# Ordering of PSUM and buffer reuse at the end of the attention pair loops, and new scratch for the differential head norm

A Trainium2 kernel in raw Bass, reviewed for correctness before it was run.

## The reference

~~~python
import math
import jax, jax.numpy as jnp
from jax import lax
import numpy as np
D_MODEL = 1024
BATCH = 1
SEQ = 1024
DEPTH = 2
DEC_BATCH = 1
DEC_SEQ = 32
PAST_LEN = 256
CHUNK = 64
QBLOCK = 128
HEAD_DIM = 64
N_RET = 6
N_FOX = 6
N_DIFF = 6
DIFF_QK = HEAD_DIM // 2
RET_W = N_RET * HEAD_DIM
FOX_W = N_FOX * HEAD_DIM
DIFF_W = N_DIFF * HEAD_DIM
MIX_W = RET_W + FOX_W + DIFF_W
IN_W = 4 * RET_W + 3 * FOX_W + N_FOX + 3 * DIFF_W
D_FF = 4 * D_MODEL
ROPE_THETA = 10000.0
EPS = 1e-6
FORGET_BIAS = 3.0
kernel_name = 'hybrid_streaming_encoder_step'
def _split_points():
    sizes = [RET_W] * 4 + [FOX_W] * 3 + [N_FOX] + [DIFF_W] * 3
    return [int(s) for s in np.cumsum(sizes)[:-1]]
def _rmsnorm(x, g):
    xf = x.astype(jnp.float32)
    y = xf * lax.rsqrt(jnp.mean(xf * xf, axis=-1, keepdims=True) + EPS)
    return (y * g.astype(jnp.float32)).astype(x.dtype)
def _group_norm(x, g, b):
    B, L = x.shape[0], x.shape[1]
    xf = x.astype(jnp.float32)
    mu = jnp.mean(xf, axis=-1, keepdims=True)
    xc = xf - mu
    y = (xc * lax.rsqrt(jnp.mean(xc * xc, axis=-1, keepdims=True) + EPS)).reshape(B, L, -1)
    return (y * g.astype(jnp.float32) + b.astype(jnp.float32)).astype(x.dtype)
def _head_rmsnorm(x, g):
    B, L = x.shape[0], x.shape[1]
    xf = x.astype(jnp.float32)
    y = (xf * lax.rsqrt(jnp.mean(xf * xf, axis=-1, keepdims=True) + EPS)).reshape(B, L, -1)
    return (y * g.astype(jnp.float32)).astype(x.dtype)
def _rope(x, pos):
    half = x.shape[-1] // 2
    inv = ROPE_THETA ** (-jnp.arange(half, dtype=jnp.float32) / half)
    ang = pos.astype(jnp.float32)[:, None] * inv[None, :]
    shp = (1, x.shape[1]) + (1,) * (x.ndim - 3) + (half,)
    cos = jnp.cos(ang).reshape(shp)
    sin = jnp.sin(ang).reshape(shp)
    xf = x.astype(jnp.float32)
    x1, x2 = xf[..., :half], xf[..., half:]
    return jnp.concatenate([x1 * cos - x2 * sin, x1 * sin + x2 * cos], axis=-1).astype(x.dtype)
def _retention(q, k, v, s0):
    B, L, H, dk = q.shape
    C = min(CHUNK, L)
    n = L // C
    log_g = jnp.log1p(-jnp.exp2(-5.0 - jnp.arange(H, dtype=jnp.float32)))
    qc = q.astype(jnp.float32).reshape(B, n, C, H, dk)
    kc = k.astype(jnp.float32).reshape(B, n, C, H, dk) * (dk ** -0.5)
    vc = v.astype(jnp.float32).reshape(B, n, C, H, -1)
    idx = jnp.arange(C, dtype=jnp.float32)
    intra_decay = jnp.exp(log_g[:, None, None] * jnp.abs(idx[:, None] - idx[None, :]))
    scores = jnp.einsum('bnihd,bnjhd->bnhij', qc, kc) * intra_decay
    intra = jnp.einsum('bnhij,bnjhe->bnihe', scores, vc)
    k_w = jnp.exp((C - 1.0 - idx)[:, None] * log_g[None, :])
    u = jnp.einsum('bnjhd,bnjhe->nbhde', kc * k_w[:, :, None], vc)
    chunk_decay = jnp.exp(C * log_g)[:, None, None]
    def step(s, u_c):
        return chunk_decay * s + u_c, s
    s_last, s_before = lax.scan(step, s0.astype(jnp.float32), u)
    q_w = jnp.exp((idx + 1.0)[:, None] * log_g[None, :])
    cross = jnp.einsum('bnihd,nbhde->bnihe', qc * q_w[:, :, None], s_before)
    out = (intra + cross).reshape(B, L, H, -1)
    return out.astype(q.dtype), s_last
def _fox_attention(q, k, v, fq, fk, q_pos, k_pos):
    B, Lq, H, d = q.shape
    qb_len = min(QBLOCK, Lq)
    nb = Lq // qb_len
    scale = d ** -0.5
    q_blocks = q.reshape(B, nb, qb_len, H, d).transpose(1, 0, 2, 3, 4)
    f_blocks = fq.reshape(B, nb, qb_len, H).transpose(1, 0, 2, 3)
    p_blocks = q_pos.reshape(nb, qb_len)
    fk_t = jnp.transpose(fk, (0, 2, 1))[:, :, None, :]
    def block(args):
        qq, fqq, pq = args
        s = jnp.einsum('bqhd,bkhd->bhqk', qq, k, preferred_element_type=jnp.float32) * scale
        s = s + jnp.transpose(fqq, (0, 2, 1))[:, :, :, None] - fk_t
        mask = k_pos[None, :] <= pq[:, None]
        p = jax.nn.softmax(jnp.where(mask, s, -jnp.inf), axis=-1)
        return jnp.einsum('bhqk,bkhd->bqhd', p.astype(v.dtype), v)
    out = lax.map(block, (q_blocks, f_blocks, p_blocks))
    return out.transpose(1, 0, 2, 3, 4).reshape(B, Lq, H, d)
def _diff_attention(q, k, v, lam, q_pos, k_pos):
    B, Lq, H, _, dq = q.shape
    qb_len = min(QBLOCK, Lq)
    nb = Lq // qb_len
    scale = dq ** -0.5
    q_blocks = q.reshape(B, nb, qb_len, H, 2, dq).transpose(1, 0, 2, 3, 4, 5)
    p_blocks = q_pos.reshape(nb, qb_len)
    k_chunk = k_pos // CHUNK
    def block(args):
        qq, pq = args
        s = jnp.einsum('bqhcd,bkhcd->cbhqk', qq, k, preferred_element_type=jnp.float32) * scale
        mask = k_chunk[None, :] <= (pq // CHUNK)[:, None]
        p = jax.nn.softmax(jnp.where(mask, s, -jnp.inf), axis=-1)
        a = p[0] - lam * p[1]
        return jnp.einsum('bhqk,bkhd->bqhd', a.astype(v.dtype), v)
    out = lax.map(block, (q_blocks, p_blocks))
    return out.transpose(1, 0, 2, 3, 4).reshape(B, Lq, H, -1)
def _token_mixers(h, pos, k_pos, past, lam_init, w_in, b_forget, ret_norm_g, ret_norm_b,
                  lam_q1, lam_k1, lam_q2, lam_k2, diff_norm_g):
    B, L, _ = h.shape
    proj = h @ w_in
    rq, rk, rv, rg, fq, fk, fv, ff, dq, dk, dv = jnp.split(proj, _split_points(), axis=-1)
    rq = _rope(rq.reshape(B, L, N_RET, HEAD_DIM), pos)
    rk = _rope(rk.reshape(B, L, N_RET, HEAD_DIM), pos)
    rv = rv.reshape(B, L, N_RET, HEAD_DIM)
    fq = fq.reshape(B, L, N_FOX, HEAD_DIM)
    fk = fk.reshape(B, L, N_FOX, HEAD_DIM)
    fv = fv.reshape(B, L, N_FOX, HEAD_DIM)
    logf = jax.nn.log_sigmoid(ff.astype(jnp.float32) + b_forget.astype(jnp.float32))
    dq = _rope(dq.reshape(B, L, N_DIFF, 2, DIFF_QK), pos)
    dk = _rope(dk.reshape(B, L, N_DIFF, 2, DIFF_QK), pos).reshape(B, L, N_DIFF, HEAD_DIM)
    dv = dv.reshape(B, L, N_DIFF, HEAD_DIM)
    if past is None:
        s0 = jnp.zeros((B, N_RET, HEAD_DIM, HEAD_DIM), jnp.float32)
        fk_all, fv_all, logf_all, dk_all, dv_all = fk, fv, logf, dk, dv
    else:
        pfk, pfv, plogf, pdk, pdv, s0 = past
        fk_all = jnp.concatenate([pfk.astype(fk.dtype), fk], axis=1)
        fv_all = jnp.concatenate([pfv.astype(fv.dtype), fv], axis=1)
        logf_all = jnp.concatenate([plogf.astype(jnp.float32), logf], axis=1)
        dk_all = jnp.concatenate([pdk.astype(dk.dtype), dk], axis=1)
        dv_all = jnp.concatenate([pdv.astype(dv.dtype), dv], axis=1)
    r_out, s_new = _retention(rq, rk, rv, s0)
    r_out = jax.nn.silu(rg) * _group_norm(r_out, ret_norm_g, ret_norm_b)
    f_cum = jnp.cumsum(logf_all, axis=1)
    f_out = _fox_attention(fq, fk_all, fv_all, f_cum[:, -L:], f_cum, pos, k_pos)
    lq1, lk1 = lam_q1.astype(jnp.float32), lam_k1.astype(jnp.float32)
    lq2, lk2 = lam_q2.astype(jnp.float32), lam_k2.astype(jnp.float32)
    lam = jnp.exp(jnp.sum(lq1 * lk1)) - jnp.exp(jnp.sum(lq2 * lk2)) + lam_init
    d_out = _diff_attention(dq, dk_all.reshape(B, -1, N_DIFF, 2, DIFF_QK), dv_all, lam, pos, k_pos)
    d_out = _head_rmsnorm(d_out, diff_norm_g) * (1.0 - lam_init)
    mix = jnp.concatenate([r_out, f_out.reshape(B, L, FOX_W), d_out.astype(r_out.dtype)], axis=-1)
    return mix, (fk, fv, logf, dk, dv, s_new)
def _trunk_layer(x, c, pos, k_pos, past, lam_init, norm1_g, norm2_g, w_ada, b_ada, w_in, b_forget,
                 ret_norm_g, ret_norm_b, lam_q1, lam_k1, lam_q2, lam_k2, diff_norm_g, w_out, w_up, w_down):
    mod = jax.nn.silu(c) @ w_ada + b_ada
    sh1, sc1, g1, sh2, sc2, g2 = jnp.split(mod[:, None, :], 6, axis=-1)
    h = _rmsnorm(x, norm1_g) * (1.0 + sc1) + sh1
    mix, new_state = _token_mixers(h, pos, k_pos, past, lam_init, w_in, b_forget, ret_norm_g, ret_norm_b,
                                   lam_q1, lam_k1, lam_q2, lam_k2, diff_norm_g)
    x = x + g1 * (mix @ w_out)
    h = _rmsnorm(x, norm2_g) * (1.0 + sc2) + sh2
    x = x + g2 * (jnp.square(jax.nn.relu(h @ w_up)) @ w_down)
    return x, new_state
def setup_inputs(seed: int = 0) -> dict:
    key = jax.random.key(seed)
    ks = jax.random.split(key, 32)
    f32 = jnp.float32
    def nrm(k, shape, scale):
        return jax.random.normal(k, shape, f32) * scale
    return {
        'x_prompt': nrm(ks[0], (BATCH, SEQ, D_MODEL), 1.0),
        'x_sample': nrm(ks[1], (DEC_BATCH, DEC_SEQ, D_MODEL), 1.0),
        'cache_fox_k': nrm(ks[2], (DEPTH, DEC_BATCH, PAST_LEN, N_FOX, HEAD_DIM), 1.0),
        'cache_fox_v': nrm(ks[3], (DEPTH, DEC_BATCH, PAST_LEN, N_FOX, HEAD_DIM), 1.0),
        'cache_fox_logf': jax.nn.log_sigmoid(nrm(ks[4], (DEPTH, DEC_BATCH, PAST_LEN, N_FOX), 1.0) + FORGET_BIAS),
        'cache_diff_k': nrm(ks[5], (DEPTH, DEC_BATCH, PAST_LEN, N_DIFF, HEAD_DIM), 1.0),
        'cache_diff_v': nrm(ks[6], (DEPTH, DEC_BATCH, PAST_LEN, N_DIFF, HEAD_DIM), 1.0),
        'state_ret': nrm(ks[7], (DEPTH, DEC_BATCH, N_RET, HEAD_DIM, HEAD_DIM), 0.5),
        'c_prompt': nrm(ks[8], (BATCH, D_MODEL), 1.0),
        'c_sample': nrm(ks[9], (DEC_BATCH, D_MODEL), 1.0),
        'norm1_g': 1.0 + nrm(ks[10], (DEPTH, D_MODEL), 0.05),
        'norm2_g': 1.0 + nrm(ks[11], (DEPTH, D_MODEL), 0.05),
        'w_ada': nrm(ks[12], (DEPTH, D_MODEL, 6 * D_MODEL), D_MODEL ** -0.5),
        'b_ada': nrm(ks[13], (DEPTH, 6 * D_MODEL), 0.02),
        'w_in': nrm(ks[14], (DEPTH, D_MODEL, IN_W), D_MODEL ** -0.5),
        'b_forget': FORGET_BIAS + nrm(ks[15], (DEPTH, N_FOX), 0.1),
        'ret_norm_g': 1.0 + nrm(ks[16], (DEPTH, RET_W), 0.05),
        'ret_norm_b': nrm(ks[17], (DEPTH, RET_W), 0.02),
        'lam_q1': nrm(ks[18], (DEPTH, DIFF_QK), 0.1),
        'lam_k1': nrm(ks[19], (DEPTH, DIFF_QK), 0.1),
        'lam_q2': nrm(ks[20], (DEPTH, DIFF_QK), 0.1),
        'lam_k2': nrm(ks[21], (DEPTH, DIFF_QK), 0.1),
        'diff_norm_g': 1.0 + nrm(ks[22], (DEPTH, DIFF_W), 0.05),
        'w_out': nrm(ks[23], (DEPTH, MIX_W, D_MODEL), MIX_W ** -0.5),
        'w_up': nrm(ks[24], (DEPTH, D_MODEL, D_FF), D_MODEL ** -0.5),
        'w_down': nrm(ks[25], (DEPTH, D_FF, D_MODEL), D_FF ** -0.5),
        'final_g': 1.0 + nrm(ks[26], (D_MODEL,), 0.05),
    }
def reference(x_prompt, x_sample, cache_fox_k, cache_fox_v, cache_fox_logf, cache_diff_k, cache_diff_v,
              state_ret, c_prompt, c_sample, norm1_g, norm2_g, w_ada, b_ada, w_in, b_forget,
              ret_norm_g, ret_norm_b, lam_q1, lam_k1, lam_q2, lam_k2, diff_norm_g, w_out, w_up, w_down,
              final_g):
    lp = x_prompt.shape[1]
    ls = x_sample.shape[1]
    past_len = cache_fox_k.shape[2]
    p_pos = jnp.arange(lp, dtype=jnp.int32)
    s_pos = past_len + jnp.arange(ls, dtype=jnp.int32)
    s_kpos = jnp.arange(past_len + ls, dtype=jnp.int32)
    xp, xs = x_prompt, x_sample
    p_new, s_new = [], []
    for li in range(DEPTH):
        lam_init = 0.8 - 0.6 * math.exp(-0.3 * li)
        layer_w = (norm1_g[li], norm2_g[li], w_ada[li], b_ada[li], w_in[li], b_forget[li],
                   ret_norm_g[li], ret_norm_b[li], lam_q1[li], lam_k1[li], lam_q2[li], lam_k2[li],
                   diff_norm_g[li], w_out[li], w_up[li], w_down[li])
        xp, ps = _trunk_layer(xp, c_prompt, p_pos, p_pos, None, lam_init, *layer_w)
        past = (cache_fox_k[li], cache_fox_v[li], cache_fox_logf[li], cache_diff_k[li], cache_diff_v[li],
                state_ret[li])
        xs, ss = _trunk_layer(xs, c_sample, s_pos, s_kpos, past, lam_init, *layer_w)
        p_new.append(ps)
        s_new.append(ss)
    y_prompt = _rmsnorm(xp, final_g)
    y_sample = _rmsnorm(xs, final_g)
    p_fox_k = jnp.stack([s[0] for s in p_new])
    p_fox_v = jnp.stack([s[1] for s in p_new])
    p_fox_logf = jnp.stack([s[2] for s in p_new])
    p_diff_k = jnp.stack([s[3] for s in p_new])
    p_diff_v = jnp.stack([s[4] for s in p_new])
    p_ret_state = jnp.stack([s[5] for s in p_new])
    s_fox_k = jnp.stack([s[0] for s in s_new])
    s_fox_v = jnp.stack([s[1] for s in s_new])
    s_fox_logf = jnp.stack([s[2] for s in s_new])
    s_diff_k = jnp.stack([s[3] for s in s_new])
    s_diff_v = jnp.stack([s[4] for s in s_new])
    s_ret_state = jnp.stack([s[5] for s in s_new])
    return (y_prompt, y_sample, p_fox_k, p_fox_v, p_fox_logf, p_diff_k, p_diff_v, p_ret_state,
            s_fox_k, s_fox_v, s_fox_logf, s_diff_k, s_diff_v, s_ret_state)
_drawn_inputs = setup_inputs
def setup_inputs(seed=0):
    import zlib
    import numpy as np
    out = dict(_drawn_inputs(seed))
    spreads = {}
    factors = {'cache_fox_logf': 12.008,
     'ret_norm_g': 3.54,
     'ret_norm_b': 8.0,
     'lam_q1': 3.147,
     'lam_q2': 2.898,
     'lam_k2': 5.83,
     'diff_norm_g': 2.706}
    for name, (base, spread) in spreads.items():
        noise = np.random.default_rng([zlib.crc32(name.encode()), seed]).standard_normal(out[name].shape)
        drawn = base * np.exp(spread * noise) if base else spread * noise
        out[name] = __import__('jax').numpy.asarray(drawn.astype(out[name].dtype))
    for name, factor in factors.items():
        out[name] = (out[name] * factor).astype(out[name].dtype)
    return out
~~~

## The kernel before

This version failed with a data race:

~~~text
PsumBankConflict: PSUM bank conflict (core 0): PE WRITE(ps) and the earlier DVE READ(ps) both use PSUM bank 6, partitions 64-95, and nothing orders them: the earlier instruction is DVE instruction #623 and engine PE is only synchronized with DVE instructions through #622. Two engines may not access one 2048-byte PSUM bank within the same 32-partition quadrant at the same time, reads included and whether or not their bytes overlap (here partitions 64-127 on DVE and 0-127 on PE): the bank is one single-ported RAM per partition and the hardware does not arbitrate. On trn2 the NEFF runs to completion and NRT reports TRAINIUM_NC_ERROR_TYPE_PSUM_COLLISION (NRT_EXEC_COMPLETED_WITH_ERR, code 1004), a colliding read can return corrupted data and a colliding Activation or DVE write is mostly dropped; measured for every pairing of a PE write, an Activation read or write and a DVE read or write in one block, clean across quadrants and across banks. Order the two with a semaphore wait, or put them on different banks. (neuron-cc's scheduler fences such pairs, in a pass concourse does not run; Tile serializes the accesses to each PSUM bank.)
Prior Instruction I-8415 : DVE TensorTensor wait:S[m1_inverse]>=R[DVE_tmp_8412] out=[dt.float32@qT_101_set+68096:[[1056, 64], [1, 512]]] in=[dt.float32@ps_set+265216:[[4096, 64], [1, 512]], dt.float32@qT_101_set+68096:[[1056, 64], [1, 512]]] op=AluOpType.mult  update:S[m1_blocked]++1
[cut]
~~~

Parts that the change does not touch are left out, as marked.

~~~python
import numpy as np
import concourse.bass as bass
import concourse.mybir as mybir
D, FF, L = 1024, 4096, 2
TP, TS, PAST, CHUNK = 1024, 32, 256, 64
T = TP + TS
KB = D // 128
HD, PAIRS = 64, 3
GW = 352
GROUPS = T // GW
QT = 9
NKEY = T + PAST
UNIT = 1024
UNITS = [4, 3, 3]
OUT_UNITS = 4
MLP_CHUNKS, FB = 8, 4
PAIR_BASE = [0, 16, 29]
OUT_BASE = [12, 25, 38]
MLP_BASE = 42
NU = MLP_BASE + 8 * MLP_CHUNKS
ADA_UNITS, ADA_SLOTS = 48, 6
EPS = 1e-6
NEG = -1e30
PHASES = 11
PRIME = 3
# ... lines 26 to 41 left out
PRODUCTS = key_products()
NP = len(PRODUCTS)
BLOCK_END = [i for i, p in enumerate(PRODUCTS) if p[8]]
COMPONENTS = [0, 2, 4]
STEPS = [0, 13, 11]
STEPS_AT = {5: [0, 1], 6: [2, 3], 7: [4], 8: [5], 9: [6], 10: [7], 11: [8], 14: [9, 10]}
# ... lines 48 to 64 left out
def build(nc, I, O):
    F32, F32R, BF = mybir.dt.float32, mybir.dt.float32r, mybir.dt.bfloat16
    ALU, ACT, AX = mybir.AluOpType, mybir.ActivationFunctionType, mybir.AxisListType
# ... lines 68 to 89 left out
    sel_pair = sb("sel_pair", [128, 2, 32], BF)
    head_mean = sb("head_mean", [128, 128])
    rope_r = sb("rope_r", [128, QT, 2, 32])
    rope_d = sb("rope_d", [128, QT, 2, 16])
# ... lines 94 to 103 left out
    final_g = sb("final_g", [128, KB])
    vec = sb("vec", [128, 3, 3])
    bias_f = sb("bias_f", [6, 1])
    lam_v = sb("lam_v", [128, 4, 32])
# ... lines 108 to 118 left out
    region_a = place[0]
    mix_hi, e = at("mix_hi", [128, PAIRS * T], F32R, region_a)
    mix_lo, region_b = at("mix_lo", [128, PAIRS * T], F32R, e)
    mod_row, _ = at("mod_row", [2, 512], F32, region_a)
    act_hi, e = at("act_hi", [128, FB * T], F32R, region_a)
    act_lo, e = at("act_lo", [128, FB * T], F32R, e)
    relu_b, e = at("relu_b", [128, 2, GW], F32, e)
    sq_b, mlp_end = at("sq_b", [128, 2, GW], F32, e)
    ada_w, _ = at("ada_w", [128, ADA_SLOTS, UNIT], F32, mlp_end)
    sq, e = at("sq", [128, 2, GW], F32, region_b)
    tn, e = at("tn", [128, 2, GW], F32, e)
    rb, e = at("rb", [128, 2, GW], F32, e)
    assert e <= mlp_end
    kT, e = at("kT", [128, NKEY], F32, region_b)
    qT, e = at("qT", [128, T], F32, e)
    v_tok, e = at("v_tok", [128, 11, 3, HD], F32, e)
    pT, _ = at("pT", [128, 2, 512], F32, e)
    qk_tok, e = at("qk_tok", [128, 2, 256], F32, e)
    rope_tmp, e = at("rope_tmp", [128, 512], F32, e)
    own = e
    o_tok, e = at("o_tok", [128, QT, 128], F32, own)
    gate, e = at("gate", [128, T], F32, e)
    states, e = at("states", [128, 19, HD], F32, e)
    s_mix, e = at("s_mix", [128, 2, 128], F32, e)
    decay, e = at("decay", [128, 2, 128], F32, e)
    sq_r, _ = at("sq_r", [128, QT * 128], F32, e)
    stack_k, stack_q = [None, None], [None, None]
    sq_d, _ = at("sq_d", [128, T], F32, own)
    rstd_d, _ = at("rstd_d", [128, T], F32, own + 4 * NKEY)
    e = own
    for z in range(2):
        stack_k[z], e = at(f"stack_k{z}", [128, NKEY], F32R, e)
        stack_q[z], e = at(f"stack_q{z}", [128, T], F32R, e)
    cum_bf, _ = at("cum_bf", [128, NKEY], BF, e)
    v_flat = v_tok[:].rearrange("p t y d -> p t (y d)")
    fz, e = at("fz", [6, T], F32, region_b)
    fe, e = at("fe", [6, T], F32, e)
    cum, e = at("cum", [6, NKEY], F32, e)
    cum_mid, e = at("cum_mid", [6, NKEY], BF, e)
    tri, e = at("tri", [128, 128 + 512], F32, e)
    lf_tok, e = at("lf_tok", [128, 11, 6], F32, e)
    wf_raw, e = at("wf_raw", [128, 176], F32, e)
    wf_hi, e = at("wf_hi", [128, 176], F32R, e)
    wf_lo, e = at("wf_lo", [128, 176], F32R, e)
    assert e <= own + 2 * 4 * (NKEY + T)
    ps = nc.alloc_psum_tensor("ps", [128, 8, 512], F32)
    psf = ps[:].rearrange("p b c -> p (b c)")
    def S(name):
        return nc.alloc_semaphore(name)
    passed, const_in, layer_in, act_self, dve_self, pool_hi = S("passed"), S("const_in"), S("layer_in"), S("act_self"), S("dve_self"), S("pool_hi")
    act_done, dve_done = S("act_done"), S("dve_done")
    ada_in = [S(f"ada_in{i}") for i in range(ADA_SLOTS)]
    raw_in = [S("raw_in0"), S("raw_in1")]
    ada_used, raw_used, w_ready, w_used = S("ada_used"), S("raw_used"), S("w_ready"), S("w_used")
    cond_exp, cond_ready = S("cond_exp"), S("cond_ready")
    mod_ps, mod_rowed, mod_turned, mod_kept = S("mod_ps"), S("mod_rowed"), S("mod_turned"), S("mod_kept")
# ... lines 175 to 184 left out
    M = []
    for m in range(3):
        names = ["proj", "qk_kept", "v_kept", "turned", "qkT_kept", "o_ps", "o_kept", "stat", "rstd", "normed",
                 "mix_turned", "mix_hi_kept", "mix_lo_kept", "kv_out", "cache_k", "cache_v"]
        names += [["u_ps", "state_kept", "s_ps", "s_kept", "gate_ps", "gate_exp", "gate_kept", "y_pre", "y_gated",
                   "decay_in", "state_in", "state_out"],
                  ["step", "step_used", "k_high", "q_high", "copies", "low", "parts", "st", "exped", "pv", "inverse",
                   "blocked", "framed", "sel_kept"],
                  ["step", "step_used", "k_high", "q_high", "copies", "low", "parts", "st", "exped", "pv", "inverse",
                   "blocked", "framed", "squared", "ms", "rstd_kept", "scaled"]][m]
        M.append({n: S(f"m{m}_{n}") for n in names})
    def head_of(m, a):
        return a if m == 1 else a // 2
    CONSTS = [(ident[:], "c_ident"), (mean_of[:], "c_mean"), (ident_bf[:], "c_ident_bf"), (mask_bf[:], "c_mask"),
              (sel[:], "c_sel"), (head_mean[:], "c_head_mean"), (rope_r[:], "c_rope_r"), (rope_d[:], "c_rope_d"), (kw_t[:], "c_kw"), (qw_t[:], "c_qw"),
              (cd_t[:], "c_cd"), (consts[:], "c_consts"), (final_g[:], "final_g"), (x[:], "x"), (cond[:], "c")]
    LAYER = [(ada_bias[:], "b_ada"), (norm_g[:], "norm_g"), (vec[:], "vec"), (bias_f[:], "b_forget"), (lam_v[:], "lam"),
# ... lines 202 to 204 left out
    def from_layer(name, li):
        src = I[name][ds(li, 1)]
        dims = "abcdef"[:len(src.shape) - 1]
        return src.rearrange(f"o {' '.join(dims)} -> (o {dims[0]}) {' '.join(dims[1:])}")
    def pair_ap(a, n):
        src = a[ds(n, 1)]
        dims = "abcdef"[:len(src.shape) - 1]
        return src.rearrange(f"o {' '.join(dims)} -> (o {dims[0]}) {' '.join(dims[1:])}")
# ... lines 213 to 215 left out
    PASSES = [(w_hi, 0), (w_lo, 0), (w_hi, 1)]
    with nc.Block() as block:
# ... lines 218 to 264 left out
        def _(pe):
# ... lines 266 to 354 left out
            def retention(s, n, ub):
# ... lines 356 to 364 left out
                def scores(i):
# ... lines 366 to 370 left out
                    mm(ps[0:r, 4 + i % 2, 0:r], kT[64 * h:64 * h + 64, 128 * t:128 * t + r],
                       qT[64 * h:64 * h + 64, 128 * t:128 * t + r], start=True, stop=True).then_inc(s["s_ps"], 1)
                scores(0)
                for i in range(18):
# ... lines 375 to 405 left out
            def attention(m, s, n):
                NC, NS = COMPONENTS[m], STEPS[m]
# ... lines 408 to 418 left out
                def step(a, k):
# ... lines 420 to 428 left out
                    if k < 0:
                        settle(pe)
                        for c0, w in ((0, 512), (512, 512)) if k == -2 else ((1024, NKEY - 1024),):
                            last = mm(ps[64:96, bank + c0 % 1024 // 512, 0:w], sel_pair[0:96, a, :], cum_bf[0:96, c0:c0 + w],
                                      start=True, stop=True)
                    elif k < 9:
                        r = rows(k)
# ... lines 436 to 439 left out
                        for b in range((nk + 511) // 512):
                            w = min(512, nk - 512 * b)
                            diagonal = (k // 4 == b and k < 8) or (k == 8 and m == 1)
                            todo = operands(a, False)
                            for y, (sk, sq_, rk) in enumerate(todo):
                                last = mm(ps[0:r, bank + b, 0:w], sq_[0:rk, 128 * k:128 * k + r],
                                          sk[0:rk, k0 + 512 * b:k0 + 512 * b + w], start=(y == 0),
                                          stop=(y == len(todo) - 1 and not diagonal), skip_group_check=True)
                            if diagonal:
                                d0 = 128 * (k % 4) if k < 8 else 0
                                last = mm(ps[0:r, bank + b, d0:d0 + r], ident_bf[0:r, 0:r], mask_bf[0:r, m - 1, 0:r],
                                          start=False, stop=True, skip_group_check=True)
                    else:
                        pe.wait_ge(s["parts"], n * NC + (a + 1))
                        settle(pe)
                        for t in range(8) if k == 9 else (8,):
                            r = rows(t)
                            c0 = 128 * (t % 8)
                            last = mm(ps[96:98, bank + c0 // 512, c0 % 512:c0 % 512 + r], nm_parts[0:r, t, :],
                                      ident[0:r, 0:r], start=True, stop=True, skip_group_check=True)
                    last.then_inc(s["step"], 1)
                def score(a, i):
# ... lines 462 to 468 left out
                    diagonal = diagonal and not (qb == 2 and m == 2)
                    todo = operands(a, True)
                    for y, (sk, sq_, rk) in enumerate(todo):
                        last = mm(ps[0:kr, 4 + g % 2, 0:w], sk[0:rk, k0:k0 + kr], sq_[0:rk, q0:q0 + w], start=(y == 0),
                                  stop=(y == len(todo) - 1 and not diagonal), skip_group_check=True)
                    if diagonal:
                        r = min(kr, w)
                        last = mm(ps[0:r, 4 + g % 2, 0:r], mask_bf[0:r, m - 1, 0:r], ident_bf[0:r, 0:r],
                                  start=False, stop=True, skip_group_check=True)
                    last.then_inc(s["st"], 1)
                def weigh(a, i):
                    qb, q0, w, k0, kr, vt, diagonal, first, end = PRODUCTS[i]
                    g, o, h = a * NP + i, 3 * a + qb, head_of(m, a)
                    if first and o >= 2:
                        pe.wait_ge(s["blocked"], n * (NC * 3) + (o - 1))
                    pe.wait_ge(s["exped"], n * (NC * NP) + (g + 1))
                    settle(pe)
                    c0 = q0 - (512 * qb if qb < 2 else TP)
                    mm(ps[:, 6 + o % 2, c0:c0 + w], v_flat[0:kr, vt, HD * h:HD * h + 128], pT[0:kr, g % 2, 0:w],
                       start=first, stop=end, skip_group_check=True).then_inc(s["pv"], 1)
                if m == 2:
                    for k in range(NS):
                        step(0, k)
                for a in range(NC):
                    if m == 1:
                        for k in range(NS):
                            step(a, k)
                    score(a, 0)
                    for i in range(NP):
                        if i + 1 < NP:
                            score(a, i + 1)
                        if m == 2 and a + 1 < NC:
                            for k in STEPS_AT.get(i, ()):
                                step(a + 1, k)
                        weigh(a, i)
                if m == 2:
                    for g in range(GROUPS):
                        pe.wait_ge(s["squared"], n * 3 + (g + 1))
                        mm(ps[:, g, 0:GW], head_mean[:], sq_d[:, g * GW:(g + 1) * GW], start=True,
                           stop=True).then_inc(s["ms"], 1)
            def out_proj(m, li):
                begin(pe, li, [3, 6, 8][m])
                c = li * 3 + m
                settle(pe)
                with pe.Fori(0, 2) as r:
                    for s in range(2):
                        pe.wait_ge(w_ready, li * NU + r * 2 + (OUT_BASE[m] + s + 1))
                        for o in range(2):
                            for g in range(GROUPS):
                                i = (s * 2 + o) * 3 + g
                                pe.wait_ge(out_kept, c * 24 + r * 12 + (i - 6 + 1 + 6))
                                for k in range(3):
                                    for w, low in PASSES:
                                        last = mm(ps[:, i % 6, 0:GW], w[:, s, k * 256 + o * 128:k * 256 + o * 128 + 128],
                                                  (mix_lo if low else mix_hi)[:, k * T + g * GW:k * T + (g + 1) * GW],
                                                  start=(k == 0 and w is w_hi and not low), stop=(k == 2 and low == 1))
                                last.then_inc(out_ps, 1)
                        pe.wait_ge(out_ps, c * 24 + r * 12 + ((s * 2 + 2) * 3))
                        pe.sem_inc(w_used, 1)
            def forget(li):
                begin(pe, li, 4)
                pe.wait_ge(f_wsplit, li + 1)
                for g in range(GROUPS):
                    for k in range(KB):
                        for w, low in ((wf_hi, 0), (wf_lo, 0), (wf_hi, 1)):
                            last = mm(ps[:, g, 0:GW], w[:, 6 * k:6 * k + 128],
                                      (h_lo if low else h_hi)[:, k * T + g * GW:k * T + (g + 1) * GW],
                                      start=(k == 0 and w is wf_hi and not low), stop=(k == KB - 1 and low == 1))
# ... lines 537 to 545 left out
                for b in range(2):
                    for t in range(4 * b + 4):
                        c0 = max(128 * t, 512 * b)
                        w = 512 * (b + 1) - c0
                        u0 = 0 if 128 * t >= 512 * b else 128
                        mm(ps[0:6, 4 + b, c0 - 512 * b:512], lf_tok[:, t, :], tri[:, u0:u0 + w], start=(t == 0),
                           stop=(t == 4 * b + 3), skip_group_check=True)
                mm(ps[0:6, 6, 0:288], lf_tok[:, 9, :], tri[:, 0:288], start=True, stop=False, skip_group_check=True)
                mm(ps[0:6, 6, 128:288], lf_tok[:, 10, :], tri[:, 0:160], start=False, stop=False, skip_group_check=True)
                mm(ps[0:6, 6, 256:288], lf_tok[0:TS, 8, :], tri[0:TS, 0:TS], start=False, stop=True,
                   skip_group_check=True).then_inc(f_cum, 1)
            def mlp(li):
                begin(pe, li, 10)
                settle(pe)
                with pe.Fori(0, MLP_CHUNKS) as f:
                    n = li * MLP_CHUNKS + f
                    ub = li * NU + f * 8 + MLP_BASE
                    for b in range(FB):
                        pe.wait_ge(w_ready, ub + (b + 1))
                        for g in range(GROUPS):
# ... lines 566 to 570 left out
                            for k in range(KB):
                                for w, low in PASSES:
                                    last = mm(ps[:, i % 6, 0:GW], w[:, b % 2, k * 128:(k + 1) * 128],
                                              (h_lo if low else h_hi)[:, k * T + g * GW:k * T + (g + 1) * GW],
                                              start=(k == 0 and w is w_hi and not low), stop=(k == KB - 1 and low == 1))
# ... lines 576 to 615 left out
        def _(act):
            own_ = Chain(act, act_self)
            A = nc.scalar.activation
# ... lines 619 to 647 left out
            def squares(c, g):
                for k in range(KB):
                    act.wait_ge(sq_used, c * 24 + (g * KB + k + 1))
                    A(sq[:, k % 2, :], x[:, k * T + g * GW:k * T + (g + 1) * GW], ACT.Square, bias=zero).then_inc(sq_ready, 1)
            def root(c, g):
                act.wait_ge(ms_ready, c * 3 + (g + 1))
# ... lines 654 to 672 left out
            def pairs(m, li):
# ... lines 674 to 686 left out
                with act.Fori(0, PAIRS) as j:
                    n = li * PAIRS + j
                    def turned(t):
                        r, c0 = rows(t), 128 * t
                        act.wait_ge(s["turned"], n * 9 + (t + 1))
                        A(qT[:, c0:c0 + r], ps[:, 4 + t % 2, 0:r], ACT.Copy, scale=scale)
                        A(kT[:, c0:c0 + r], ps[:, 4 + t % 2, 128:128 + r], ACT.Copy).then_inc(s["qkT_kept"], 1)
                    for t in range(QT):
                        r = rows(t)
                        act.wait_ge(s["proj"], n * 9 + (t + 1))
                        if t == 0:
# ... lines 698 to 704 left out
                            else:
                                act.dma_start(kT[:, T:NKEY], pair_ap(I["cache_k"][m - 1], n)).then_inc(s["cache_k"], 16)
                                for h in range(2):
                                    act.dma_start(v_tok[:, 9:11, 2 * h, :], pair_ap(I["cache_v"][m - 1], n)[
# ... lines 709 to 714 left out
                    if m:
                        act.wait_ge(s["qkT_kept"], n * 9 + 9)
                        act.dma_start(pair_ap(O["k"][m - 1], n), kT[:, 0:T]).then_inc(s["kv_out"], 16)
                        act.wait_ge(s["v_kept"], n * 9 + 9)
                        for h in range(2):
# ... lines 720 to 740 left out
                    for i, (bank, c0, w) in enumerate(((4, 0, 512), (5, 512, 512), (3, 1024, 32)) if m == 0 else ()):
                        act.wait_ge(s["mix_turned"], n * 3 + (i + 1))
                        settle(act)
                        if m == 0:
                            A(sq_r[:, c0:c0 + w], ps[:, bank, 0:w], ACT.Identity, bias=vec[:, 1, ds(j, 1)],
                              scale=vec[:, 0, ds(j, 1)]).then_inc(s["y_pre"], 1)
                            act.wait_ge(s["y_gated"], n * 3 + (i + 1))
                            A(mix_hi[:, ds(j * T + c0, w)], sq_r[:, c0:c0 + w], ACT.Copy).then_inc(s["mix_hi_kept"], 1)
                    own_.restart(settle)
                if m:
# ... lines 751 to 754 left out
            def attention(m, s, n, j):
                NC, NS = COMPONENTS[m], STEPS[m]
                def high(a, part):
# ... lines 758 to 767 left out
                    if part == 0:
# ... lines 769 to 771 left out
                        if a == 0:
                            act.wait_ge(s["cache_k"], (n + 1) * 16)
                            act.wait_ge(s["qkT_kept"], n * 9 + 9)
                        A(sk[b:b + w, :], kT[b:b + w, :], ACT.Copy).then_inc(s["k_high"], 1)
                    elif part == 1:
                        A(sq_[b:b + w, :], qT[b:b + w, :], ACT.Copy).then_inc(s["q_high"], 1)
                    elif part == 2:
                        A(twice_k, kT[b:b + w, :], ACT.Copy)
                        last = A(twice_q, qT[b:b + w, :], ACT.Copy)
                        if m == 1 or a < 3:
                            last.then_inc(s["copies"], 1)
                        else:
                            own_.link(last)
                    elif m == 2 and a == 3:
                        A(sk[0:32, :], kT[96:128, :], ACT.Copy)
                        A(sq_[0:32, :], qT[96:128, :], ACT.Copy)
                        act.wait_ge(s["low"], n * NC + (a + 1))
                        A(sk[96:98, :], consts[96:98, 2:3].to_broadcast([2, NKEY]), ACT.Identity,
                          bias=consts[96:98, 3:4]).then_inc(s["copies"], 1)
                def exps(a, i):
                    qb, q0, w, k0, kr, vt, diagonal, first, end = PRODUCTS[i]
                    g = a * NP + i
                    if g >= 2:
                        act.wait_ge(s["pv"], n * (NC * NP) + (g - 1))
                    act.wait_ge(s["st"], n * (NC * NP) + (g + 1))
                    A(pT[0:kr, g % 2, 0:w], ps[0:kr, 4 + g % 2, 0:w], ACT.Exp, bias=zero[0:kr]).then_inc(s["exped"], 1)
                def inverse(a, qb):
                    o, h = 3 * a + qb, head_of(m, a)
                    act.wait_ge(s["pv"], n * (NC * NP) + (a * NP + BLOCK_END[qb] + 1))
                    if m == 2 and a % 2:
                        dst = kT
                        if qb == 0:
                            act.wait_ge(s["kv_out"], (n + 1) * (STORES[m] * 16) + 1)
                    else:
                        dst = qT
                    if qb == 0:
                        act.wait_ge(s["low"], n * NC + min(a + m, NC))
                    c0, w = ((0, 512), (512, 512), (TP, TS))[qb]
                    d = dst[64 * h:64 * h + 64, c0:c0 + w]
                    own_.link(A(d, ps[64 - 64 * h:128 - 64 * h, 6 + o % 2, 0:w], ACT.Ln, bias=zero[0:64]))
                    A(d, d, ACT.Exp, bias=zero[64 * h:64 * h + 64], scale=-1.0).then_inc(s["inverse"], 1)
                for part in range(3):
                    high(0, part)
                for a in range(NC):
                    for i in range(NP):
                        exps(a, i)
                        if m == 2 and a + 1 < NC and 1 <= i <= 4:
                            high(a + 1, i - 1)
                        if i - 1 in BLOCK_END:
                            inverse(a, BLOCK_END.index(i - 1))
                    inverse(a, 2)
                    if m == 1 and a == 0:
                        for part in range(3):
                            high(1, part)
                if m == 2:
                    for g in range(GROUPS):
                        if g == 0:
                            act.wait_ge(s["blocked"], (n + 1) * (NC * 3))
                        A(sq_d[:, g * GW:(g + 1) * GW], qT[:, g * GW:(g + 1) * GW], ACT.Square,
                          bias=zero).then_inc(s["squared"], 1)
                    for g in range(GROUPS):
                        act.wait_ge(s["ms"], n * 3 + (g + 1))
                        r = rstd_d[:, g * GW:(g + 1) * GW]
                        own_.link(A(r, ps[:, g, 0:GW], ACT.Ln, bias=eps))
                        A(r, r, ACT.Exp, bias=zero, scale=-0.5).then_inc(s["rstd_kept"], 1)
                for g in range(GROUPS):
                    if m == 1:
                        act.wait_ge(s["blocked"], (n + 1) * (NC * 3))
                    else:
                        act.wait_ge(s["scaled"], n * 3 + (g + 1))
                    settle(act)
                    A(mix_hi[:, ds(j * T + g * GW, GW)], qT[:, g * GW:(g + 1) * GW],
                      ACT.Copy).then_inc(s["mix_hi_kept"], 1)
            def forget(li):
                begin(act, li, 4)
                act.wait_ge(layer_in, (li + 1) * 16 * len(LAYER))
                act.dma_start(wf_raw[:], from_layer("w_forget", li)).then_inc(f_in, 16)
                act.dma_start(tri[:], I["c_tri"]).then_inc(f_in, 16)
                act.dma_start(lf_tok[:, 9:11, :], from_layer("cache_logf", li)).then_inc(f_in, 16)
                act.wait_ge(f_z, li + 1)
                own_.link(A(fe[:], fe[:], ACT.Exp, bias=zero[0:6], scale=-1.0))
                A(fe[:], fe[:], ACT.Ln, bias=one[0:6]).then_inc(f_ln, 1)
                act.wait_ge(f_log, li + 1)
                act.dma_start(from_layer2(O["logf"], li), fz[:]).then_inc(f_out, 16)
                act.wait_ge(f_out, (li + 1) * 16)
                done()
            def from_layer2(a, li):
                return a[ds(li, 1)].rearrange("o p c -> (o p) c")
            def mlp(li):
                begin(act, li, 10)
                settle(act)
                with act.Fori(0, MLP_CHUNKS) as f:
                    n = li * MLP_CHUNKS + f
                    for b in range(FB):
                        for g in range(GROUPS):
# ... lines 867 to 873 left out
                            act.wait_ge(up_relu, n * 12 + (i + 1))
                            A(act_hi[:, b * T + g * GW:b * T + (g + 1) * GW], relu_b[:, i % 2, :], ACT.Square,
                              bias=zero).then_inc(up_hi, 1)
                done()
# ... lines 878 to 909 left out
        def _(dve):
# ... lines 911 to 922 left out
            link(v.reciprocal(cond_e[:], cond_e[:]))
            v.tensor_tensor(cond[:], cond[:], cond_e[:], ALU.mult).then_inc(cond_ready, 1)
            own_.restart(settle)
            def done():
# ... lines 927 to 981 left out
            def rotate(m, t, bank):
# ... lines 983 to 986 left out
                G = 256 // (2 * half)
# ... lines 988 to 1000 left out
            def pairs(m, li):
# ... lines 1002 to 1010 left out
                with dve.Fori(0, PAIRS) as j:
                    n = li * PAIRS + j
                    if m == 1:
                        v.tensor_copy(sel_pair[:], sel[:, ds(j * 2, 2), :]).then_inc(s["sel_kept"], 1)
                    for t in range(QT):
                        r = rows(t)
# ... lines 1017 to 1039 left out
            def retention(s, n, j):
# ... lines 1041 to 1052 left out
                def decayed(i):
# ... lines 1054 to 1058 left out
                    v.tensor_tensor(s_mix[0:r, i % 2, 0:r], ps[0:r, 4 + i % 2, 0:r], decay[0:r, h, 0:r],
                                    ALU.mult).then_inc(s["s_kept"], 1)
                decayed(0)
                for i in range(18):
# ... lines 1063 to 1067 left out
                    v.tensor_scalar(o_tok[0:r, t, 64 * h:64 * h + 64], ps[0:r, 6 + i % 2, 0:64],
                                    qw_t[0:r, ds(j * 2 + h, 1)], None, ALU.mult).then_inc(s["o_kept"], 1)
            def attention(m, s, n, j):
                NC, NS = COMPONENTS[m], STEPS[m]
                dve.sem_inc(s["framed"], 1)
                def low(a):
# ... lines 1074 to 1085 left out
                    dve.wait_ge(s["q_high"], n * NC + (a + 1))
                    v.tensor_tensor(low_q, qT[b:b + w, :], sq_[b:b + w, :].bitcast(F32), ALU.subtract).then_inc(s["low"], 1)
                def step(a, k):
                    pair = a * NS + k
# ... lines 1090 to 1092 left out
                    if k < 0:
                        c0, w = (0, 1024) if k == -2 else (1024, NKEY - 1024)
                        last = v.tensor_copy(stack_k[1][64:96, c0:c0 + w], src[64:96, 0:w])
                    elif k < 9:
                        r = rows(k)
                        nk = 128 * (k + 1) if k < 8 else TS + PAST
                        last = v.tensor_reduce(nm[0:r, k:k + 1], src[0:r, 0:nk], AX.X, ALU.max, negate=True)
                    else:
                        c0, w = (0, 1024) if k == 9 else (TP, TS)
# ... lines 1102 to 1108 left out
                def block(a, qb):
                    o, h = 3 * a + qb, head_of(m, a)
                    c0, w = ((0, 512), (512, 512), (TP, TS))[qb]
                    dst = (kT if m == 2 and a % 2 else qT)[64 * h:64 * h + 64, c0:c0 + w]
                    y = qT[64 * h:64 * h + 64, c0:c0 + w]
                    dve.wait_ge(s["inverse"], n * (NC * 3) + (o + 1))
                    last = v.tensor_tensor(dst, ps[64 * h:64 * h + 64, 6 + o % 2, 0:w], dst, ALU.mult)
                    if m == 2 and a % 2:
                        link(last)
                        last = v.scalar_tensor_tensor(y, dst, lam_n[64 * h:64 * h + 64], y, ALU.mult, ALU.add)
                    last.then_inc(s["blocked"], 1)
                low(0)
                if m == 2:
# ... lines 1122 to 1140 left out
            def post(m, s, n, j):
                if m == 0:
                    dve.wait_ge(s["o_kept"], n * 18 + 18)
                    o = o_tok[:].rearrange("p t (h d) -> p (t h) d", h=2)
                    sqs = sq_r[:].rearrange("p (a d) -> p a d", d=64)
                    link(v.tensor_reduce(st3[:], o, AX.X, ALU.add))
                    link(v.tensor_scalar(st3[:], st3[:], 1.0 / HD, None, ALU.mult))
                    link(v.tensor_tensor(o, o, st3[:].unsqueeze(2).to_broadcast([128, 18, 64]), ALU.subtract))
                    link(v.tensor_tensor(sqs, o, o, ALU.mult))
                    v.tensor_reduce(st1[:], sqs, AX.X, ALU.add).then_inc(s["stat"], 1)
                    dve.wait_ge(s["rstd"], n + 1)
                    v.tensor_tensor(o, o, st2[:].unsqueeze(2).to_broadcast([128, 18, 64]), ALU.mult).then_inc(s["normed"], 1)
                    for g in range(GROUPS):
                        z = gate[:, g * GW:(g + 1) * GW]
                        dve.wait_ge(s["gate_exp"], n * 3 + (g + 1))
                        own_.mark(v.tensor_tensor(z, z, ps[:, g, 0:GW], ALU.mult))
                    for i, (bank, c0, w) in enumerate(((4, 0, 512), (5, 512, 512), (3, 1024, 32))):
                        y = sq_r[:, c0:c0 + w]
                        dve.wait_ge(s["y_pre"], n * 3 + (i + 1))
                        if i == 0:
                            own_.wait(own_.k)
                        v.tensor_tensor(y, y, gate[:, c0:c0 + w], ALU.mult).then_inc(s["y_gated"], 1)
                        dve.wait_ge(s["mix_hi_kept"], n * 3 + (i + 2))
                        v.tensor_tensor(mix_lo[:, ds(j * T + c0, w)], y, mix_hi[:, ds(j * T + c0, w)].bitcast(F32),
                                        ALU.subtract).then_inc(s["mix_lo_kept"], 1)
                    return
                for g in range(GROUPS):
                    z = qT[:, g * GW:(g + 1) * GW]
                    if m == 2:
                        dve.wait_ge(s["rstd_kept"], n * 3 + (g + 2))
                        v.scalar_tensor_tensor(z, z, vec[:, 2, ds(j, 1)], rstd_d[:, g * GW:(g + 1) * GW], ALU.mult,
                                               ALU.mult).then_inc(s["scaled"], 1)
                    dve.wait_ge(s["mix_hi_kept"], n * 3 + (g + 2))
                    v.tensor_tensor(mix_lo[:, ds(j * T + g * GW, GW)], z, mix_hi[:, ds(j * T + g * GW, GW)].bitcast(F32),
                                    ALU.subtract).then_inc(s["mix_lo_kept"], 1)
            def residual(i, o, g, gain, out_sem):
                for a, b, q in segments(g):
                    xs = x[:, o + a:o + b] if isinstance(o, int) else x[:, ds(o + a, b - a)]
                    gs = gain(q)
                    last = v.scalar_tensor_tensor(xs, ps[:, i % 6, a - g * GW:b - g * GW], gs, xs, ALU.mult, ALU.add)
                last.then_inc(out_sem, 1)
            def out_proj(m, li):
                begin(dve, li, [3, 6, 8][m])
                c = li * 3 + m
                settle(dve)
                with dve.Fori(0, 2) as r:
                    for i in range(12):
                        dve.wait_ge(out_ps, c * 24 + r * 12 + (i + 1))
                        b, g = divmod(i, 3)
                        residual(i, r * (4 * T) + b * T, g, lambda q: mod[:, ds(r * 4 + (16 + b), 1), q], out_kept)
                done()
            def forget(li):
                begin(dve, li, 4)
                dve.wait_ge(f_in, (li + 1) * 48)
                link(v.tensor_copy(wf_hi[:], wf_raw[:]))
                v.tensor_tensor(wf_lo[:], wf_raw[:], wf_hi[:].bitcast(F32), ALU.subtract).then_inc(f_wsplit, 1)
                own_.mark(v.memset(cum_bf[:], 0.0))
                dve.wait_ge(f_ps, li + 1)
                for g in range(GROUPS):
                    last = own_.mark(v.tensor_scalar(fz[:, g * GW:(g + 1) * GW], ps[0:6, g, 0:GW], bias_f[:], None, ALU.add))
                own_.wait(last)
                v.scalar_tensor_tensor(fe[:], fz[:], -1.0, fz[:], ALU.mult, ALU.max).then_inc(f_z, 1)
                dve.wait_ge(f_z, li + 1)
                link(v.tensor_scalar(fz[:], fz[:], 0.0, None, ALU.min))
                dve.wait_ge(f_ln, li + 1)
                v.tensor_tensor(fz[:], fz[:], fe[:], ALU.subtract).then_inc(f_log, 1)
# ... lines 1207 to 1213 left out
                own_.mark(v.tensor_copy(cum[:, TP:T], ps[0:6, 6, PAST:PAST + TS]))
                link(v.tensor_copy(cum[:, T:NKEY], ps[0:6, 6, 0:PAST]))
                link(v.tensor_copy(cum_bf[0:6, :], cum[:]))
                link(v.tensor_tensor(cum[:], cum[:], cum_bf[0:6, :], ALU.subtract))
# ... lines 1218 to 1221 left out
            def mlp(li):
                begin(dve, li, 10)
                settle(dve)
                with dve.Fori(0, MLP_CHUNKS) as f:
                    n = li * MLP_CHUNKS + f
                    for b in range(FB):
                        for g in range(GROUPS):
                            i = b * 3 + g
                            dve.wait_ge(up_relu, n * 12 + (i + 1))
                            v.tensor_tensor(sq_b[:, i % 2, :], relu_b[:, i % 2, :], relu_b[:, i % 2, :],
                                            ALU.mult).then_inc(sq_kept, 1)
                            dve.wait_ge(sq_kept, n * 12 + (i + 1))
                            dve.wait_ge(up_hi, n * 12 + (i + 1))
# ... lines 1235 to 1257 left out
            for g in range(GROUPS):
                dve.wait_ge(rb_ready, 2 * L * 3 + g + 1)
                for k in range(KB):
                    xs = x[:, k * T + g * GW:k * T + (g + 1) * GW]
                    v.scalar_tensor_tensor(xs, xs, final_g[:, k:k + 1], rb[:, g % 2, :], ALU.mult, ALU.mult).then_inc(
                        y_ready, 1)
STORES = [0, 4, 4]
def tables():
# ... lines 1266 to 1290 left out
    consts = np.tile(np.array([[EPS, 1.0, 0.0, 0.0]]), (128, 1))
    consts[64:67, 3], consts[96:98, 3] = -1.0, 1.0
    lam = np.array([0.8 - 0.6 * np.exp(-0.3 * li) for li in range(L)])
    c_lam = np.tile(np.stack([lam, 1.0 - lam], 1)[:, None, :], (1, 128, 1))
# ... lines 1295 to 1345 left out
OUTPUTS = {"y": (128, KB, T), "k0": (L * 3, 128, T), "k1": (L * 3, 128, T), "v_p0": (L * 3, 128, 8, 128),
           "v_p1": (L * 3, 128, 8, 128), "v_s0": (L * 3, TS, 128), "v_s1": (L * 3, TS, 128), "logf": (L, 6, T),
           "state_p": (L * 3, 128, HD), "state_s": (L * 3, 128, HD)}
def kernel(**inputs):
# ... lines 1350 to 1353 left out
    I = {n: nc.dram_tensor(f"in_{n}", a.shape, mybir.dt.from_np(a.dtype), kind="ExternalInput").ap()
         for n, a in arrays.items()}
    O = {n: nc.dram_tensor(f"out_{n}", s, mybir.dt.float32, kind="ExternalOutput").ap() for n, s in OUTPUTS.items()}
# ... lines 1357 to 1377 left out
~~~

## The change

The change orders the end of each attention pair. TensorE now waits until VectorE has consumed every output block before it goes on to later PSUM writes, and ScalarE waits for its own operand copies before inverses overwrite `qT` or `kT`. The differential head norm no longer borrows the operand stacks. Its squares pass through the two slots of `pT`, and its reciprocal roots go into `kT`, which is dead by then.

~~~diff
--- before.py
+++ after.py
@@ -142,10 +142,8 @@
     s_mix, e = at("s_mix", [128, 2, 128], F32, e)
     decay, e = at("decay", [128, 2, 128], F32, e)
     sq_r, _ = at("sq_r", [128, QT * 128], F32, e)
     stack_k, stack_q = [None, None], [None, None]
-    sq_d, _ = at("sq_d", [128, T], F32, own)
-    rstd_d, _ = at("rstd_d", [128, T], F32, own + 4 * NKEY)
     e = own
     for z in range(2):
         stack_k[z], e = at(f"stack_k{z}", [128, NKEY], F32R, e)
         stack_q[z], e = at(f"stack_q{z}", [128, T], F32R, e)
@@ -500,12 +498,13 @@
                         if m == 2 and a + 1 < NC:
                             for k in STEPS_AT.get(i, ()):
                                 step(a + 1, k)
                         weigh(a, i)
+                pe.wait_ge(s["blocked"], (n + 1) * (NC * 3))
                 if m == 2:
                     for g in range(GROUPS):
                         pe.wait_ge(s["squared"], n * 3 + (g + 1))
-                        mm(ps[:, g, 0:GW], head_mean[:], sq_d[:, g * GW:(g + 1) * GW], start=True,
+                        mm(ps[:, g, 0:GW], head_mean[:], pT[:, g % 2, 0:GW], start=True,
                            stop=True).then_inc(s["ms"], 1)
             def out_proj(m, li):
                 begin(pe, li, [3, 6, 8][m])
                 c = li * 3 + m
@@ -805,8 +804,9 @@
                     else:
                         dst = qT
                     if qb == 0:
                         act.wait_ge(s["low"], n * NC + min(a + m, NC))
+                        act.wait_ge(s["copies"], n * NC + min(a + m, NC))
                     c0, w = ((0, 512), (512, 512), (TP, TS))[qb]
                     d = dst[64 * h:64 * h + 64, c0:c0 + w]
                     own_.link(A(d, ps[64 - 64 * h:128 - 64 * h, 6 + o % 2, 0:w], ACT.Ln, bias=zero[0:64]))
                     A(d, d, ACT.Exp, bias=zero[64 * h:64 * h + 64], scale=-1.0).then_inc(s["inverse"], 1)
@@ -826,13 +826,15 @@
                 if m == 2:
                     for g in range(GROUPS):
                         if g == 0:
                             act.wait_ge(s["blocked"], (n + 1) * (NC * 3))
-                        A(sq_d[:, g * GW:(g + 1) * GW], qT[:, g * GW:(g + 1) * GW], ACT.Square,
+                        if g == 2:
+                            act.wait_ge(s["ms"], n * 3 + 1)
+                        A(pT[:, g % 2, 0:GW], qT[:, g * GW:(g + 1) * GW], ACT.Square,
                           bias=zero).then_inc(s["squared"], 1)
                     for g in range(GROUPS):
                         act.wait_ge(s["ms"], n * 3 + (g + 1))
-                        r = rstd_d[:, g * GW:(g + 1) * GW]
+                        r = kT[:, g * GW:(g + 1) * GW]
                         own_.link(A(r, ps[:, g, 0:GW], ACT.Ln, bias=eps))
                         A(r, r, ACT.Exp, bias=zero, scale=-0.5).then_inc(s["rstd_kept"], 1)
                 for g in range(GROUPS):
                     if m == 1:
@@ -1167,9 +1169,9 @@
                 for g in range(GROUPS):
                     z = qT[:, g * GW:(g + 1) * GW]
                     if m == 2:
                         dve.wait_ge(s["rstd_kept"], n * 3 + (g + 2))
-                        v.scalar_tensor_tensor(z, z, vec[:, 2, ds(j, 1)], rstd_d[:, g * GW:(g + 1) * GW], ALU.mult,
+                        v.scalar_tensor_tensor(z, z, vec[:, 2, ds(j, 1)], kT[:, g * GW:(g + 1) * GW], ALU.mult,
                                                ALU.mult).then_inc(s["scaled"], 1)
                     dve.wait_ge(s["mix_hi_kept"], n * 3 + (g + 2))
                     v.tensor_tensor(mix_lo[:, ds(j * T + g * GW, GW)], z, mix_hi[:, ds(j * T + g * GW, GW)].bitcast(F32),
                                     ALU.subtract).then_inc(s["mix_lo_kept"], 1)
~~~

## The check

The check is the build for the chip, then a run in the instruction-level simulator with its race detector on. The run must end, and the outputs must be finite and agree with the reference within bounds. The ways it can end:

A. it passes
B. a data race: two accesses to the same memory (SBUF, PSUM or DRAM) that nothing orders, a PSUM bank conflict among them
C. a semaphore race: a wait that different increments can meet, or an increment or clear that is not ordered with a wait and can change what the wait sees
D. deadlock or hang: instructions wait on each other for ever, whether the build finds the cycle, the simulator stops, or the run times out
E. NaN or inf turns up in an output or on the way
F. wrong values: finite, but they differ from the reference by more than the check allows
G. a read of memory that was never written or still holds another tile's data, or an access out of bounds
H. the build refuses the kernel: no space, an operand or instruction that the hardware rules do not allow, or a check of the builder such as low-precision accumulation
I. the chip stops the program with an error

## The review, before the run

**Banks 6 and 7.** `weigh` writes `ps[:, 6 + o % 2]`. ScalarE reads the sums half and `block` reads the value half.
- Inside a pair, `weigh` for `o` waits for `blocked` at `o - 1`, so the last two blocks had no later guard. That is the reported conflict.
- The new wait is `(n + 1) * (NC * 3)`, which is 6 per pair for m=1 and 12 for m=2.
- `block` adds exactly one per `(a, qb)`, with no initial credit.
- `block` waits for `inverse`, which follows the linked `Ln`, so the ScalarE reads are covered too.
- No cycle: the final blocks need only `pv` values that TensorE has already issued.

**Banks 0 to 2 in the norm.** Earlier `step` reads precede the last `block` in VectorE order, so the same wait covers them. ScalarE then reads `ps[:, g, 0:GW]`. The next pair's writes to these banks must not overtake that read. The projection code is not shown. `rstd_kept` carries an offset of one (`n * 3 + (g + 2)`), which suggests a wait at the start of each pair.

**`pT` as square scratch.** `pT, _ = at(...)` does not advance `e`, so `pT` covers `qk_tok` (2048 bytes) and `rope_tmp` (2048 bytes) exactly.
- The first squares follow `blocked` at `(n + 1) * 12`, hence follow all `pv` reads.
- With g=2, slot 0 is reused after `ms` reaches `n * 3 + 1`, which is TensorE's read of g=0.
- TensorE waits for `squared` per group. The g=0 and g=1 squares need no `ms`, so there is no cycle.
- The next pair's rotation on VectorE writes the aliased bytes only after `post` has waited for all three `rstd_kept`, each of which follows its `ms`. This is safe.
- The next pair's first `exps` follows ScalarE's wait for all `ms`.
- 352 columns fit in a 512-wide slot.

**`kT` as rstd.**
- Earlier VectorE users (`low`, odd-component `block`) finish before `blocked`.
- The key store is awaited through `kv_out` in `inverse`, and ScalarE's own copies through `copies`.
- VectorE reads `kT` before it raises `scaled`. ScalarE waits for all three `scaled` before the next pair overwrites `kT`.
- 3 × 352 = 1056 = T, so the cache columns stay untouched.
- Moving off `own` also leaves any rows framed once in `stack_k0` and `stack_q0` intact for later pairs.

**`copies` wait.**
- m=1 gives 1 then 2. `high(1)` runs before any `inverse(1, ·)`.
- m=2 gives 2, 3, 4, 4. There are 15 products if the key tiles are 4, 8 and 3, so `BLOCK_END` is [3, 11, 14] and `inverse(a, 0)` comes at i=4, after `high(a+1, 3)`.
- Component 3 raises `copies` in its fourth part, so the total is 4 per pair. The wait is always met by earlier ScalarE work.

**Other checks.**
- `qT` is fully written before the squares: two 64-row heads, columns 0 to 1056.
- VectorE scales `qT` only after every square has read it.
- `head_mean` and `pT` are both used as fp32.
- In the next pair, transposed data reaches `qT` only through VectorE rotations issued after `mix_lo` has read it.
- Layout: `e = own` followed the two removed aliases, so no other address moves.
- `Ln` sees a mean square plus `eps`, so it stays finite.

**Least trust.** The earlier run stopped near the end of an m=1 pair. The later m=1 work, all of m=2 and the second layer may never have run under the detector in this form. The weakest spots are the hidden VectorE order of `low`, `step` and `block` for m=2, and the hidden TensorE waits against ScalarE's reads of banks 0 to 2. No visible line contradicts the ordering there.

Chances: A 0.55, B 0.20, C 0.03, D 0.07, E 0.03, F 0.06, G 0.03, H 0.02, I 0.01.

Forecast: A

## The result

The version passed the check.

## Why

**Banks 6 and 7, the reported conflict.** The tool's instruction writes `qT` at element 68096 with row pitch 1056, which is 64 × 1056 + 512. That is partition 64, column 512. With `m1_inverse`, it is `block(1, 1)` for m=1, so o = 3 + 1 = 4 and the bank is 6.

Before the change, TensorE's last wait on `blocked` in the pair was the one for o = 5: `pe.wait_ge(s["blocked"], n * (NC * 3) + (o - 1))`, or 6n + 4. It covers o = 0 to 3 only. Block 4 was therefore unordered against whatever TensorE wrote to bank 6 next.

The new `pe.wait_ge(s["blocked"], (n + 1) * (NC * 3))` is 6n + 6, and `block` adds one per `(a, qb)`. Each `block` waits for `inverse`, whose Exp follows the linked `Ln` that reads the other PSUM half, so the ScalarE reads are covered as well.

The wait had to stand outside `if m == 2:`. Inside it, m=1 would have kept the fault. For m=2 the wait is close to redundant, since `squared` already follows ScalarE's own wait on `blocked`.

**`pT` as scratch.** The first two squares follow `blocked` at 12(n + 1), hence every `weigh` read of `pT`. The third square reuses slot 0 after `act.wait_ge(s["ms"], n * 3 + 1)`, TensorE's read of group 0. Without that wait, group 2 could overwrite group 0's operand.

`pT` also lies over `qk_tok` and `rope_tmp`. VectorE's `post` waits on `rstd_kept`, and each increment of that in ScalarE's norm loop follows its `ms`. The last value, 3n + 4, needs one credit from lines left out; the finished run shows that the waits were met.

**`kT` as the root buffer.** `inverse` waits for `kv_out` before component 1 first overwrites `kT`. VectorE's earlier reads end before `blocked` reaches 12(n + 1). ScalarE waits for all three `scaled`, each raised after VectorE's read, before it leaves the pair. Three groups of 352 end at column 1056, short of the cache columns.

**The `copies` wait.** ScalarE waits on its own increments, so they must come earlier in its order. For m=2 and a=2 the wait is 4n + 4, and the fourth increment is in `high(3, 3)`, run at i = 4 before `if i - 1 in BLOCK_END:`. A first block one product shorter would put `inverse(2, 0)` ahead of it, and ScalarE would wait for itself.

**What the evidence does not settle.**
- The TensorE write that collided is not printed. The next pair's `weigh` at o = 0 is ordered through `exped`, and `out_proj` uses banks 0 to 5, so a left-out line is the likely source.
- The order of the next pair's TensorE writes to banks 0 to 2 against ScalarE's reads of them is in left-out lines; only the pass speaks for it.
- The new PE wait alone, without the other edits, was not run. Neither a fault from the old `sq_d` and `rstd_d`, which lay over the first 1056 columns of `stack_k0` and all of `stack_q0`, nor a need for the `copies` wait is shown.

## On a chip

The simulator pass does not show the accuracy of ScalarE's Ln and Exp on a chip, on which the inverses and root means rest: the Trainium skill, page "ScalarE: Activation LUTs", gives measured `exp` errors of up to 165 ULP for inputs in [1,2). Whether the simulator reproduces those tables is not shown, and no chip run is shown.

## The review in hindsight

The forecast was right. The step that decided it was counting the new wait per pair, "6 per pair for m=1 and 12 for m=2", against one increment per `(a, qb)`, then following `block` back through `inverse` to the `Ln` so that both readers of the bank were covered. Placing `inverse(a, 0)` "at i=4, after `high(a+1, 3)`" closed one way in which the change could have hung ScalarE on itself.

One claim went past the printed code. The review says that next-pair data reaches `qT` "only through VectorE rotations issued after `mix_lo` has read it". The reference applies no rope to the m=1 heads, and the lines that keep their queries and keys are left out, so for m=1 that order was assumed. The change did not touch it, and the run found nothing there.

The review also named the hidden m=2 VectorE order among its weakest spots, and did not say that `squared` already tied TensorE to `blocked` for m=2. The new wait mattered chiefly for m=1.

## What to carry to other kernels

When a ring of PSUM banks is guarded by "wait for the use two back", the last two uses of each outer trip have no guard unless the next writer is ordered after them in some other way; check the full count at the end of the trip. Count readers on every engine, because the Trainium skill, page "PSUM — Partial Sum Buffer", says that any two of TensorE, ScalarE and VectorE that use one bank and quadrant at the same time collide, reads included. When scratch moves into a buffer thought dead, list its last readers, its aliases and its next writers, and find a wait for each. When an engine waits on its own semaphore, check that the increment comes earlier in that engine's order.
